# A change to a kernel

A Trainium2 kernel in raw Bass. Each change is traced through the code before it is run; then its result is given, and at the end why.

## The inputs

From the reference program:

~~~python
D_MODEL = 1024
BATCH = 1
SEQ = 128
DEPTH = 2
DEC_BATCH = 1
DEC_SEQ = 128
PAST_LEN = 128
GRID_W = 64
GLA_HEADS = 4
GLA_DK = 64
GLA_DV = 128
GLA_KEY = GLA_HEADS * GLA_DK
GLA_VAL = GLA_HEADS * GLA_DV
GLA_GATE_RANK = 16
GLA_GATE_NORM = 16.0
GLA_CHUNK = 64
CONV_CH = 256
CONV_WIDTH = 31
NA_HEADS = 4
NA_HD = 64
NA_DIM = NA_HEADS * NA_HD
NA_WIN_ROWS = 8
NA_WIN_COLS = 16
NA_QBLOCK = 16
NA_KBLOCK = NA_QBLOCK + NA_WIN_COLS
MIX_WIDTH = GLA_VAL + CONV_CH + NA_DIM
IN_SPLITS = (GLA_KEY, GLA_KEY, GLA_VAL, GLA_VAL, 2 * GLA_GATE_RANK, 2 * CONV_CH, NA_DIM, NA_DIM, NA_DIM)
IN_WIDTH = 2 * GLA_KEY + 2 * GLA_VAL + 2 * GLA_GATE_RANK + 2 * CONV_CH + 3 * NA_DIM
N_EXPERTS = 64
TOP_K = 8
N_GROUPS = 8
TOPK_GROUPS = 4
EXPERT_DIM = 256
SHARED_DIM = 256
ROUTED_SCALE = 2.5
MOE_BLOCK = 128
EPS = 1e-6
kernel_name = 'hybrid_gla_conv_natten_moe_diffusion_step'
~~~

The reference program's inputs, by name, type and shape:

~~~text
x_prompt: float32 [1, 128, 1024]
x_sample: float32 [1, 128, 1024]
state_gla: float32 [1, 2, 2, 4, 64, 128]
cache_na_k: float32 [1, 2, 4, 128, 64]
cache_na_v: float32 [1, 2, 4, 128, 64]
c: float32 [1, 1024]
c_ctx: float32 [1024]
w_ada: float32 [2, 1024, 6144]
b_ada: float32 [2, 6144]
norm_mix: float32 [2, 1024]
norm_ffn: float32 [2, 1024]
w_in: float32 [2, 1024, 2848]
gla_w_gate: float32 [2, 2, 16, 256]
gla_b_gate: float32 [2, 2, 256]
gla_out_norm: float32 [2, 128]
conv_dw: float32 [2, 31, 256]
conv_dw_b: float32 [2, 256]
conv_ln_g: float32 [2, 256]
conv_ln_b: float32 [2, 256]
conv_pw: float32 [2, 256, 256]
na_q_norm: float32 [2, 64]
na_k_norm: float32 [2, 64]
na_rpb: float32 [2, 4, 15, 31]
w_out: float32 [2, 1024, 1024]
router_w: float32 [2, 1024, 64]
router_bias: float32 [2, 64]
exp_w_gate: float32 [2, 64, 1024, 256]
exp_w_up: float32 [2, 64, 1024, 256]
exp_w_down: float32 [2, 64, 256, 1024]
sh_w_gate: float32 [2, 1024, 256]
sh_w_up: float32 [2, 1024, 256]
sh_w_down: float32 [2, 256, 1024]
~~~

## The kernel

This version passes the check below. Parts that the changes do not touch are left out, as marked.

~~~python
import concourse.bass as bass
from concourse import mybir
F32 = mybir.dt.float32
BF16 = mybir.dt.bfloat16
ALU = mybir.AluOpType
ACT = mybir.ActivationFunctionType
AX = mybir.AxisListType
P = 128
D = 1024
KT = D // P
DEPTH = 2
STREAMS = 2
HEADS = 4
DK = 64
DV = 128
PAIRS = HEADS // 2
RANK = 16
CONV_CH = 256
TAPS = 31
HALO = TAPS // 2
GRID_W = 64
WIN_ROWS = 8
WIN_COLS = 16
RPB_COLS = 2 * WIN_COLS - 1
RPB_HEAD = (2 * WIN_ROWS - 1) * RPB_COLS
IN_WIDTH = 2848
EXPERTS = 64
GROUPS = 8
PER_GROUP = EXPERTS // GROUPS
TOP_K = 8
TOP_GROUPS = 4
FF = 256
ROUTED_SCALE = 2.5
EPS = 1e-6
LEVELS = 7
NEVER = -1e30
SLOTS = 4
SLOT = 3 * KT * FF
ADA_CHUNKS = 12
ADA_FIRST = 4
IN_CHUNKS = [(1536, 544), (0, 512), (512, 512), (2080, 768), (1024, 512)]
OUT_CHUNKS = 2
PRE_SLOTS = 3
C_ADA = len(IN_CHUNKS)
C_OUT = C_ADA + ADA_CHUNKS
C_SH = C_OUT + OUT_CHUNKS
PRE = C_SH + 1
ADA_LATER = ADA_CHUNKS - ADA_FIRST
ADA_EARLY = 5
ADA_GLA = 9
UNITS_IN = [(0, 0, 2 * RANK, True, None)] + [(0, 2 * RANK + P * j, P, True, None) for j in range(4)]
# ... lines 52 to 55 left out
LAST_UNIT = [max(u for u, unit in enumerate(UNITS_IN) if unit[0] == c) for c in range(len(IN_CHUNKS))]
PROJ_BANKS = (2, 3, 6, 7)
STORES = 4
TILE = 32
WIDTHS = [(4,), (1, 1, 1, 1), (2, 2), (3, 1), (2, 2), (1, 1, 1, 1), (3, 1), (2, 2), (2, 2), (1, 1, 1, 1),
          (3, 1), (2, 2), (2, 2), (1, 1, 1, 1), (3, 1), (2, 2), (2, 2), (3, 1), (1, 1, 1, 1), (2, 2), (3, 1),
          (2, 1, 1), (2, 2), (3, 1), (2, 2), (1, 1, 1, 1)]
PASSES = len(WIDTHS)
WIDE = [sum(ws.count(w) for ws in WIDTHS) for w in range(5)]
def placed():
    at = {w: sum(WIDE[w + 1:]) for w in range(1, 5)}
    experts = []
    for ws in WIDTHS:
        first = 0
        experts.append([])
        for w in ws:
            experts[-1].append((at[w], first, w))
            at[w] += 1
            first += w
    return experts
PLACED = placed()
LOADED = [(p, r) for p, experts in enumerate(PLACED) for r, first, w in experts]
EXPERT_PASS = [p for p, r in LOADED]
assert sorted(r for p, r in LOADED) == list(range(EXPERTS)) and all(sum(ws) == P // TILE for ws in WIDTHS)
LEFT_ROUNDS = 2
R_DW, R_DWB, R_LNG, R_LNB, R_ON, R_QN, R_KN, R_END = 0, 31, 32, 33, 34, 35, 36, 37
SIGNALS = """x_loaded c_loaded const_set const_step matrices c_sig c_step first_in0 first_in1
# ... lines 83 to 93 left out
def rpb_window(rpb, layer, head, half):
    flat = rpb.rearrange("l h r c -> l (h r c)")
    first = head * RPB_HEAD + (WIN_ROWS - 2 + half) * RPB_COLS + (WIN_COLS - 1) - (GRID_W - 1)
    row = flat[layer, first:first + 1]
    ap = [list(d) for d in row.ap]
    return bass.AP(row.tensor, row.offset, [[1, GRID_W], [RPB_COLS, 2], [1, GRID_W]])
def expert_slot(e):
    return (e + 2) % SLOTS
def build(nc, A):
    def sb(name, shape, dt=F32):
        return nc.alloc_sbuf_tensor(name, shape, dt)
    s = {name: nc.alloc_semaphore(name) for name in SIGNALS}
    ring = sb("ring", [P, SLOTS, SLOT])
# ... lines 107 to 150 left out
        def __init__(self, base):
            self.base, self.at = base, 0
        def take(self, n):
            self.at += n
            return self.base[:, self.at - n:self.at]
# ... lines 156 to 174 left out
    E = h[:, :, :].rearrange("p s (l n) -> p s l n", n=P)
    X = hT[:, :, :].rearrange("p k n -> p (k n)").rearrange("p (b l n) -> p b l n", b=2, n=P)
# ... lines 177 to 188 left out
    Y = hTf[:, 0:D]
    tmf = tm[:].rearrange("p l n -> p (l n)")
    G = [tmf[:, 128 * b:128 * (b + 1)].bitcast(BF16).rearrange("p (s n) -> p s n", s=STREAMS)
         for b in range(2)]
    S = tmf[:, 384:640].rearrange("p (s n) -> p s n", s=STREAMS)
# ... lines 194 to 211 left out
    order_i = naf[0:EXPERTS, 1348:1412].bitcast(mybir.dt.int32)
# ... lines 213 to 216 left out
    ps = nc.alloc_psum_tensor("ps", [P, 8, 512], F32)
    def bank(b, lo=0, hi=512):
        return ps[:, b, lo:hi]
    const_steps = [0]
    def step(ins):
        const_steps[0] += 1
        ins.then_inc(s["const_step"], 1)
    def steps_done(eng):
        eng.wait_ge(s["const_step"], const_steps[0])
    def keep(view, cond, fill, base, pattern, mult):
        step(nc.gpsimd.affine_select(out=view, in_=view, compare_op=cond, fill=fill, base=base,
                                     pattern=pattern, channel_multiplier=mult))
    def number(view, pattern, base=0, mult=0):
        step(nc.gpsimd.iota(view, pattern, base=base, channel_multiplier=mult,
                            allow_small_or_imprecise_dtypes=True))
    def halves(lv):
        w = P >> (lv + 1)
        return ([t[:, lv, :].rearrange("p (b a r) -> p b a r", a=2, r=w)[:, :, a, :]
                 for t in (mf, mb, maskf, maskb)] for a in range(2))
    def ada_product(w, out):
        for kt in range(KT):
            for c in range(4):
                last = nc.tensor.matmul(out[32 * c:32 * (c + 1), :], cs[:, kt, :], w[:, kt, P * c:P * (c + 1)],
                                        start=(kt == 0), stop=(kt == KT - 1))
        return last
    def ada_weights(slot):
        return ring[:, slot, 0:KT * 512].rearrange("p (k n) -> p k n", k=KT)
    def ada_columns(which, n):
        return A["w_ada"][which, :, 512 * n:512 * (n + 1)].rearrange("(p k) n -> p k n", k=KT)
    def load_bias(eng, which, lo, hi, sem):
        for c in range(4):
            eng.dma_start(ada[32 * c + 2:32 * c + 3, lo:hi, :],
                          A["b_ada"][bass.ds(which, 1), :].rearrange("l (n c m) -> l n c m", c=4, m=P)[:, lo:hi, c, :])\
               .then_inc(sem, 16)
    CONSTANTS = ((cs, 0.0), (ident, 0.0), (flip, 0.0), (pick, 0.0), (mf, 1.0), (mb, 1.0), (suf, 1.0), (maskf, 1.0),
# ... lines 252 to 255 left out
    with nc.Block() as block:
        @block.gpsimd
        def _(pool):
            number(wanted[:], [[1, LEFT_ROUNDS * P]])
            number(expert_no[:], [[0, EXPERTS]], mult=1)
            pool.wait_ge(s["const_set"], len(CONSTANTS))
            keep(ident[:], ALU.not_equal, 1.0, 0, [[-1, P]], 1)
            keep(flip[:], ALU.not_equal, 1.0, -(P - 1), [[1, P]], 1)
            for c in range(4):
                for st in range(STREAMS):
                    keep(pick[:, c, st, :], ALU.not_equal, 1.0, -(32 * c + st), [[0, P]], 1)
            keep(mf[:, LEVELS, :], ALU.is_ge, 0.0, 0, [[1, P]], -1)
            keep(mb[:, LEVELS, :], ALU.is_ge, 0.0, 0, [[-1, P]], 1)
            keep(suf[:, 0, :], ALU.is_ge, 0.0, -1, [[-1, P]], 1)
            keep(suf[:, 1, :], ALU.is_ge, 0.0, -1, [[1, P]], -1)
            step(nc.gpsimd.memset(maskf[:, LEVELS, :], 0.0))
            rows = [maskr[64 * half:64 * half + 64, :].rearrange("p (r k) -> p r k", k=GRID_W) for half in range(2)]
            for half in range(2):
                steps_done(pool)
                keep(rows[half][:, :, 0:48], ALU.is_ge, NEVER, -(GRID_W - 1 - 8), [[0, 2], [1, 48]], 1)
            steps_done(pool)
            keep(tri8[:], ALU.is_ge, 0.0, -1, [[1, GROUPS], [-1, GROUPS]], 0)
            steps_done(pool)
            for c in range(4):
                for st in range(STREAMS):
                    keep(pick[:, c, st, :], ALU.not_equal, 1.0, -(32 * c + 2), [[0, P]], 1)
            keep(maskf[:, LEVELS, :], ALU.not_equal, 2.0, 0, [[-1, P]], 1)
            for half in range(2):
                steps_done(pool)
                keep(rows[half][:, :, 16:64], ALU.is_ge, NEVER, GRID_W - 1 + 7 - 16, [[0, 2], [-1, 48]], -1)
            steps_done(pool)
        @block.sync
        def _(sp):
            sp.dma_start(craw[:, 0, 0, :], A["c_ctx"].rearrange("(p k) -> p k", k=KT)).then_inc(s["c_loaded"], 16)
            sp.dma_start(craw[:, 0, 1, :], A["c"][0].rearrange("(p k) -> p k", k=KT)).then_inc(s["c_loaded"], 16)
            for n in range(ADA_FIRST):
                sp.dma_start(ada_weights(n), ada_columns(0, n)).then_inc(first_in[n], 16)
            for st, name in ((0, "x_prompt"), (1, "x_sample")):
                sp.dma_start(x[:, st, :], A[name][0]).then_inc(s["x_loaded"], 16)
            sp.wait_ge(s["x_loaded"], 32)
        @block.tensor
        def _(pe):
            pe.wait_ge(s["c_step"], 1)
            for n in range(ADA_FIRST):
                pe.wait_ge(first_in[n], 16)
                ada_product(ada_weights(n), ps[:, n, 0:P]).then_inc(s["first_done"], 1)
        @block.scalar
        def _(act):
            act.wait_ge(s["c_loaded"], 32)
            nc.scalar.activation(craw[:, 1], craw[:, 0], ACT.Sigmoid).then_inc(s["c_sig"], 1)
            for n in range(ADA_FIRST):
                act.wait_ge(s["first_done"], n + 1)
                nc.scalar.copy(ada[:, n, :], ps[:, n, 0:P]).then_inc(s["first_kept"], 1)
            act.wait_ge(s["first_kept"], ADA_FIRST)
            load_bias(act, 0, 0, ADA_FIRST, s["first_bias"])
            act.wait_ge(s["first_bias"], 64)
        @block.vector
        def _(dve):
            for t, val in CONSTANTS:
                nc.vector.memset(t[:], val).then_inc(s["const_set"], 1)
            dve.wait_ge(s["c_sig"], 1)
            dve.wait_ge(s["const_set"], 1)
            nc.vector.tensor_tensor(cs[:, :, 0:2].rearrange("p k s -> p s k"), craw[:, 0], craw[:, 1],
                                    ALU.mult).then_inc(s["c_step"], 1)
    def dma_in(eng, out, in_, sem):
        eng.dma_start(out, in_).then_inc(sem, 16)
    def pre_slot(n):
        return n % PRE_SLOTS
    def pre_loaded(eng, n):
        eng.wait_ge(chunk_in[pre_slot(n)], 16 * (n // PRE_SLOTS + 1))
    def load_gate_up(eng, slot, weights, sem):
        for j, w in enumerate(weights):
            dma_in(eng, slot[:, KT * FF * j:KT * FF * (j + 1)].rearrange("p (k n) -> p k n", k=KT),
                   w.rearrange("(p k) n -> p k n", k=KT), sem)
    def load_down(eng, slot, w, sem):
        dma_in(eng, slot[:, 2 * KT * FF:SLOT].rearrange("p (j n) -> p j n", j=2),
               w.rearrange("(p j) n -> p j n", j=2), sem)
    def gate_up(slot, k):
        return slot[:, 0:2 * KT * FF].rearrange("p (a k n) -> p a k n", a=2, k=KT)[:, :, k, :]
    def down(slot, j, half):
        return slot[:, 2 * KT * FF:SLOT].rearrange("p (j n) -> p j n", j=2)[:, j, 512 * half:512 * (half + 1)]
    def chunk_used(eng, n):
        if n < C_ADA:
            eng.wait_ge(s["proj_done"], LAST_UNIT[n] + 1)
        elif n < C_OUT:
            eng.wait_ge(s["ada_done"], n - C_ADA + 1)
        elif n < C_SH:
            eng.wait_ge(s["mix_shown"], 2 * (n - C_OUT + 1))
        else:
            eng.wait_ge(s["sh_done"], STREAMS)
    chunk_in = [s["chunk_in0"], s["chunk_in1"], s["chunk_in2"]]
    gate_in = [s["gate_in0"], s["gate_in1"], s["gate_in2"], s["gate_in3"]]
    down_in = [s["down_in0"], s["down_in1"], s["down_in2"], s["down_in3"]]
    N_SMALL, N_VEC, N_ATTN = 18, 8, 2 * HEADS + 2
    layers = nc.Fori(0, DEPTH)
    layer = layers.__enter__()
    following = (layer + 1) % DEPTH
    with nc.Block() as block:
        @block.sync
        def _(sp):
            dma_in(sp, gbc[:], A["norm_mix"][bass.ds(layer, 1), :].partition_broadcast(P)[:, 0, :], s["norm_in"])
            for n in range(PRE):
                if n >= PRE_SLOTS:
                    chunk_used(sp, n - PRE_SLOTS)
                slot = ring[:, pre_slot(n), :]
                sem = chunk_in[pre_slot(n)]
                if C_ADA <= n < C_OUT:
                    m = n - C_ADA
                    dma_in(sp, ada_weights(pre_slot(n)), ada_columns(layer, ADA_FIRST + m) if m < ADA_LATER else
                           ada_columns(following, m - ADA_LATER), sem)
                elif n < C_ADA:
                    c0, cw = IN_CHUNKS[n]
                    dma_in(sp, slot[:, 0:KT * cw].rearrange("p (k n) -> p k n", k=KT),
                           A["w_in"][layer, :, c0:c0 + cw].rearrange("(p k) n -> p k n", k=KT), sem)
                elif n < C_SH:
                    c0 = 512 * (n - C_OUT)
                    dma_in(sp, slot[:, 0:KT * 512].rearrange("p (k n) -> p k n", k=KT),
                           A["w_out"][layer, :, c0:c0 + 512].rearrange("(k p) n -> p k n", p=P), sem)
                else:
                    load_gate_up(sp, slot, [A[w][layer] for w in ("sh_w_gate", "sh_w_up")], s["shared_in"])
                    load_down(sp, slot, A["sh_w_down"][layer], s["shared_in"])
                if n == 1:
                    for r0, r1, name in ((R_DW, R_DWB, "conv_dw"),):
                        dma_in(sp, vec[r0:r1, :], A[name][layer], s["small_in"])
                    for r, name in ((R_DWB, "conv_dw_b"), (R_LNG, "conv_ln_g"), (R_LNB, "conv_ln_b")):
                        dma_in(sp, vec[r:r + 1, :], A[name][bass.ds(layer, 1), :], s["small_in"])
                    dma_in(sp, vec[R_ON:R_ON + 1, 0:DV], A["gla_out_norm"][bass.ds(layer, 1), :], s["small_in"])
                    dma_in(sp, vec[R_ON:R_ON + 1, DV:2 * DV], A["gla_out_norm"][bass.ds(layer, 1), :], s["small_in"])
                    for r, name in ((R_QN, "na_q_norm"), (R_KN, "na_k_norm")):
                        for j in range(CONV_CH // DK):
                            dma_in(sp, vec[r:r + 1, DK * j:DK * (j + 1)], A[name][bass.ds(layer, 1), :], s["vec_in"])
                    dma_in(sp, gk[:], A["na_k_norm"][bass.ds(layer, 1), :].partition_broadcast(P)[:, 0, :], s["small_in"])
                    for dr in range(2):
                        dma_in(sp, wg[RANK * dr:RANK * (dr + 1), 256 * dr:256 * (dr + 1)],
                               A["gla_w_gate"][layer, dr], s["small_in"])
                        dma_in(sp, wg[32:33, 256 * dr:256 * (dr + 1)],
                               A["gla_b_gate"][layer, dr:dr + 1, :], s["small_in"])
                        for e in range(2):
                            dma_in(sp, s0[DK * e:DK * (e + 1), dr, e::2, :],
                                   A["state_gla"][0, layer, dr, e::2].rearrange("h d v -> d h v"), s["small_in"])
                    dma_in(sp, wpw[:], A["conv_pw"][layer].rearrange("(c p) n -> p c n", p=P), s["small_in"])
                    dma_in(sp, wr[:], A["router_w"][layer].rearrange("(p k) n -> p k n", k=KT), s["small_in"])
                    dma_in(sp, rbias[:], A["router_bias"][bass.ds(layer, 1), :].partition_broadcast(P)[:, 0, :], s["small_in"])
                if n == C_ADA - 1:
                    sp.wait_ge(s["h_ready"], STREAMS)
                    dma_in(sp, gbc[:], A["norm_ffn"][bass.ds(layer, 1), :].partition_broadcast(P)[:, 0, :], s["norm_in"])
                if n == PRE_SLOTS:
                    for half in range(2):
                        for hh in range(HEADS):
                            sp.dma_start(
                                biasr[64 * half:64 * (half + 1), hh, :].rearrange("p (r k) -> p r k", k=GRID_W),
                                rpb_window(A["na_rpb"], layer, hh, half)).then_inc(s["attn_in"], 16)
                    for a, name in enumerate(("cache_na_k", "cache_na_v")):
                        dma_in(sp, kvc[:, a, :].rearrange("p (h d) -> p h d", h=HEADS),
                               A[name][0, layer].rearrange("h t d -> t h d"), s["attn_in"])
            sp.wait_ge(s["order_ready"], 1)
            def gate_up_free(k):
                slot = expert_slot(k)
                if k >= SLOTS:
                    sp.wait_ge(s["gu_done"], EXPERT_PASS[k - SLOTS] + 1)
                elif slot < PRE_SLOTS:
                    chunk_used(sp, max(n for n in range(PRE) if pre_slot(n) == slot))
                else:
                    sp.wait_ge(s["st_kept"], 1)
                    sp.wait_ge(s["go_ready"], STREAMS)
                    sp.wait_ge(s["stored"], 16 * STORES * (layer + 1))
            for p in range(PASSES):
                wave = [k for k in range(EXPERTS) if EXPERT_PASS[k] == p]
                e = {}
                for k in wave:
                    r = LOADED[k][1]
                    e[k] = sp.value_load(order_i[0:1, r:r + 1], min_val=0, max_val=EXPERTS - 1)
                    gate_up_free(k)
                    load_gate_up(sp, ring[:, expert_slot(k), :],
                                 [A[w][layer, bass.ds(e[k], 1)][0] for w in ("exp_w_gate", "exp_w_up")],
                                 gate_in[expert_slot(k)])
                for k in wave:
                    if k >= SLOTS:
                        sp.wait_ge(s["Y_shown"], 2 * EXPERT_PASS[k - SLOTS] + 2)
                    load_down(sp, ring[:, expert_slot(k), :], A["exp_w_down"][layer, bass.ds(e[k], 1)][0],
                              down_in[expert_slot(k)])
        def rsqrt_dve(dve, link, k, ss, v, r0, t, r, scale):
            nc.vector.tensor_scalar(v, ss, scale, EPS, ALU.mult, ALU.add).then_inc(s["var_ready"], 1)
            dve.wait_ge(s["root_ready"], k + 1)
            link(nc.vector.tensor_tensor(t, r0, r0, ALU.mult))
            link(nc.vector.tensor_tensor(t, t, v, ALU.mult))
            link(nc.vector.tensor_scalar(t, t, -0.5, 1.5, ALU.mult, ALU.add))
            link(nc.vector.tensor_tensor(r, r0, t, ALU.mult))
        def rsqrt_act(act, link, k, v, r0):
            act.wait_ge(s["var_ready"], k + 1)
            link(nc.scalar.activation(r0, v, ACT.Ln))
            nc.scalar.activation(r0, r0, ACT.Exp, scale=-0.5).then_inc(s["root_ready"], 1)
        def numbers(k, part):
            at, n = ((0, 2), (20, 16), (10, 2), (100, 4), (120, 4), (140, 2))[k]
            return sm[:, at + n * part:at + n * (part + 1)]
        N_IN, N_QK, N_CONV, N_GLA, N_FFN = 0, 1, 2, 3, 5
        conv_mean = sm[:, 150:152]
        mx = sm[:, 152:160]
        p_sum = sm[:, 160:168]
        p_inv = sm[:, 168:176]
        def decayed(eng, tt, g):
            st, a, dr = g // 4, g // 2 % 2, g % 2
            eng.wait_ge(s["E_ready"], g + 1)
            if g >= 2:
                eng.wait_ge(s["pair_shown"], 2 * (g - 1))
            q_, k_ = (t[:, a, P * st:P * (st + 1)] for t in (qT, kT))
            for lv in range(LEVELS):
# ... lines 463 to 470 left out
        def ada_bank(m):
            return bank(m % 2 if m < ADA_EARLY else 4 + m % 2 if m < ADA_GLA else 5, 0, P)
        @block.tensor
        def _(pe):
            mm = nc.tensor.matmul
            def show(n, st, b):
                for c in range(4):
                    last = mm(bank(b, P * c, P * (c + 1)), pick[:, c, st, :], ada[:, n, :], start=True, stop=True)
                return last
            def modulation(k):
                for st in range(STREAMS):
                    for half in range(2):
                        show(6 * k + 2 + half, st, 4 * st + half)
                    for half in range(2):
                        last = show(6 * k + half, st, 4 * st + 2 + half)
                    last.then_inc(s["mod_shown"], 1)
            def turn_h(k):
                for st in range(STREAMS):
                    pe.wait_ge(s["h_ready"], STREAMS * k + st + 1)
                    ht = h[:, st, :].rearrange("t (p k) -> t k p", k=KT)
                    for kt in range(KT):
                        last = nc.tensor.transpose(bank(4 * st + kt // 4, P * (kt % 4), P * (kt % 4 + 1)),
                                                   ht[:, kt, :], ident[:])
                    last.then_inc(s["hT_shown"], 1)
            def ada_step(m):
                pre_loaded(pe, C_ADA + m)
                if m == 0:
                    pe.wait_ge(s["la_ready"], STREAMS)
                elif m == ADA_EARLY + 1:
                    pe.wait_ge(s["cat_conv"], 1)
                elif m > ADA_GLA:
                    pe.wait_ge(s["ada_kept"], m)
                elif m != ADA_EARLY and m > 1:
                    pe.wait_ge(s["ada_kept"], m - 1)
                ada_product(ada_weights(pre_slot(C_ADA + m)), ada_bank(m)).then_inc(s["ada_done"], 1)
            modulation(0)
            turn_h(0)
            pe.wait_ge(s["hT_ready"], STREAMS)
            for u, (c, c0, w, by_channel, st) in enumerate(UNITS_IN):
# ... lines 510 to 513 left out
                cw = IN_CHUNKS[c][1]
                wt = ring[:, pre_slot(c), 0:KT * cw].rearrange("p (k n) -> p k n", k=KT)[:, :, c0:c0 + w]
                b = PROJ_BANKS[u % len(PROJ_BANKS)]
                for kt in range(KT):
# ... lines 518 to 609 left out
            def decays(g):
                st, a, dr = g // 4, g // 2 % 2, g % 2
                if g:
                    pe.wait_ge(s["E_ready"], g)
                m = (mf, mb)[dr]
                for b in range(2):
                    last = mm(bank(b), la[:, st, dr, P * a:P * (a + 1)],
                              m[:, 4 * b:4 * (b + 1), :].rearrange("p l n -> p (l n)"), start=True, stop=True)
                last.then_inc(s["decay_shown"], 1)
# ... lines 619 to 672 left out
            def mix(half, st, tiles):
                w = ada_weights(pre_slot(C_OUT + half))
                for kt in tiles:
                    last = mm(bank(PROJ_BANKS[2 * half + st]), cat[:, kt, P * st:P * (st + 1)], w[:, kt, :],
                              start=(kt == HEADS), stop=(kt == HEADS - 1))
                return last
            for half in range(2):
                pre_loaded(pe, C_OUT + half)
                if half == 1:
                    pe.wait_ge(s["st_kept"], 1)
                for st in range(STREAMS):
                    mix(half, st, range(HEADS, KT))
            for st in range(STREAMS):
                pe.wait_ge(s["go_ready"], st + 1)
                for hh in range(HEADS):
                    last = nc.tensor.transpose(bank(st, P * hh, P * (hh + 1)), gg[:, st, P * hh:P * (hh + 1)], ident[:])
# ... lines 689 to 744 left out
            def gather(X_bank, onehot, half):
                for k in range(KT // 2):
                    for st in range(STREAMS):
                        for part in range(3):
                            last = mm(bank(X_bank, P * k, P * (k + 1)), hs[:, part, st, KT // 2 * half + k, :],
                                      onehot[:, st],
                                      start=(st == 0 and part == 0), stop=(st == STREAMS - 1 and part == 2))
                return last
            def tiles(p):
                k0 = EXPERT_PASS.index(p)
                return [(TILE * (first + i), expert_slot(k0 + c))
                        for c, (r, first, w) in enumerate(PLACED[p]) for i in range(w)]
            def gate_up_pass(b, tiles):
                for kt in range(KT):
                    for first, slot in tiles:
                        last = mm(ps[first:first + TILE, 4, :], X_e[:, b, kt, first:first + TILE],
                                  gate_up(ring[:, slot, :], kt), start=(kt == 0), stop=(kt == KT - 1))
                return last
            def turn_weights():
                for st in range(STREAMS):
                    nc.tensor.transpose(bank(5, FF + P * st, FF + P * (st + 1)),
                                        S[:, st], ident[:])
            def turn_acts():
                a_in = acts[:, 0, :].rearrange("t (p j) -> t j p", j=2)
                for j in range(2):
                    last = nc.tensor.transpose(bank(5, P * j, P * (j + 1)), a_in[:, j, :], ident[:])
                return last
            def down_pass(tiles, half):
                for j in range(2):
                    for first, slot in tiles:
                        last = mm(ps[first:first + TILE, 7, :], turn[:, P * j + first:P * j + first + TILE],
                                  down(ring[:, slot, :], j, half), start=(j == 0), stop=(j == 1))
                return last
            def scatter():
                for st in range(STREAMS):
                    for half in range(2):
                        last = mm(bank(2 * st + half), turn[:, FF + P * st:FF + P * (st + 1)],
                                  Y[:, 512 * half:512 * (half + 1)], start=False, stop=False, skip_group_check=True)
                return last
# ... lines 784 to 798 left out
                        last = mm(bank(2 * st + half), sh_actT[:, st, P * j:P * (j + 1)], down(shared, j, half),
                                  start=False, stop=False, skip_group_check=True)
                last.then_inc(s["sh_done"], 1)
            for p in range(PASSES):
                q = p % 2
                used = [EXPERT_PASS.index(p) + c for c in range(len(PLACED[p]))]
                for k in used:
                    pe.wait_ge(gate_in[expert_slot(k)], 32 * (k // SLOTS + 1))
                pe.wait_ge(s["X_kept"], 2 * p + 2)
                gate_up_pass(q, tiles(p)).then_inc(s["gu_done"], 1)
                if p:
                    pe.wait_ge(s["Y_kept"], 2 * p)
                    scatter().then_inc(s["scattered"], 1)
                pe.wait_ge(s["S_ready"], p + 1)
                turn_weights()
                pe.wait_ge(s["act_done"], p + 1)
                turn_acts().then_inc(s["turned"], 1)
                if p + 1 < PASSES:
                    pe.wait_ge(s["G_ready"], p + 2)
                    gather(6, G[1 - q], 0).then_inc(s["X_shown"], 1)
                for k in used:
                    pe.wait_ge(down_in[expert_slot(k)], 16 * (k // SLOTS + 1))
                pe.wait_ge(s["turn_kept"], p + 1)
                down_pass(tiles(p), 0).then_inc(s["Y_shown"], 1)
                if p + 1 < PASSES:
                    pe.wait_ge(s["X_kept"], 2 * p + 3)
                    gather(6, G[1 - q], 1).then_inc(s["X_shown"], 1)
                pe.wait_ge(s["Y_kept"], 2 * p + 1)
                down_pass(tiles(p), 1).then_inc(s["Y_shown"], 1)
            pe.wait_ge(s["Y_kept"], 2 * PASSES)
            scatter().then_inc(s["scattered"], 1)
            left_any = pe.value_load(any_left_i[0:1, 0:1], min_val=0, max_val=STREAMS * P)
            with pe.If(left_any > 0):
                pe.wait_ge(s["scattered"], PASSES)
                pe.sem_inc(s["left_done"], 1)
                left_tiles = [(TILE * i, 0) for i in range(P // TILE)]
                with pe.Fori(0, EXPERTS) as k:
                    tokens = pe.value_load(left_i[0:1, bass.ds(k, 1)], min_val=0, max_val=STREAMS * P)
                    for r in range(LEFT_ROUNDS):
                        m = k * LEFT_ROUNDS + r + 1
                        with pe.If(tokens > P * r):
                            pe.wait_ge(s["left_G"], m)
                            gather(6, G[0], 0).then_inc(s["left_Xs"], 1)
# ... lines 842 to 862 left out
        def _(act):
            count = [0]
            def link(ins):
                count[0] += 1
                ins.then_inc(s["act_step"], 1)
                act.wait_ge(s["act_step"], count[0])
            def two(b):
                return ps[:, b:b + 2, :].rearrange("p b n -> p (b n)")
            def squares(k):
                for st in range(STREAMS):
                    if k == N_FFN:
                        act.wait_ge(s["x_mid"], 3 + st)
                    last = nc.scalar.activation(h[:, st, :], x[:, st, :], ACT.Square,
                                                accum_out=numbers(k, 0)[:, st:st + 1])
                last.then_inc(s["square_done"], 1)
            def keep_hT(k):
                for st in range(STREAMS):
                    act.wait_ge(s["hT_shown"], STREAMS * k + st + 1)
                    nc.scalar.copy(hT[:, :, P * st:P * (st + 1)], two(4 * st).rearrange("p (k n) -> p k n", n=P))\
                      .then_inc(s["hT_ready"], 1)
            squares(0)
            rsqrt_act(act, link, N_IN, numbers(N_IN, 1), numbers(N_IN, 2))
            def keep_ada(m):
                act.wait_ge(s["ada_done"], m + 1)
                nc.scalar.copy(ada[:, (ADA_FIRST + m) % ADA_CHUNKS, :], ada_bank(m)).then_inc(s["ada_kept"], 1)
            keep_hT(0)
            for u, (c, c0, w, by_channel, st) in enumerate(UNITS_IN):
# ... lines 890 to 892 left out
                if u == 0:
                    last = nc.scalar.copy(lrT[0:2 * RANK, :], ps[0:2 * RANK, b, 0:STREAMS * P])
                elif c == 0:
                    last = nc.scalar.copy(ci[:, u - 1, :], wide)
                elif c == 1 and u < 7:
                    last = nc.scalar.mul(qT[:, u - 5, :], wide, float(DK) ** -0.5)
                elif c == 1:
                    last = nc.scalar.copy(kT[:, u - 7, :], wide)
                else:
# ... lines 902 to 976 left out
            act.wait_ge(s["X_ready"], 8)
            nc.scalar.copy(hflat[0:DK, 0:1024], ps[0:DK, 6:8, :].rearrange("p b n -> p (b n)")).then_inc(s["st_kept"], 1)
            for st in range(STREAMS):
                rsqrt_act(act, link, N_GLA + st, numbers(N_GLA + st, 1), numbers(N_GLA + st, 2))
# ... lines 981 to 984 left out
            act.wait_ge(s["bias_next"], 64)
            act.wait_ge(s["stored"], layer * (16 * STORES) + 16 * STORES)
            squares(N_FFN)
            rsqrt_act(act, link, N_FFN, numbers(N_FFN, 1), numbers(N_FFN, 2))
# ... lines 989 to 1011 left out
            def keep_X(b, half):
                return nc.scalar.copy(X_e[:, b, KT // 2 * half:KT // 2 * (half + 1), :],
                                      bank(6).rearrange("p (k n) -> p k n", n=P))
# ... lines 1015 to 1023 left out
            for p in range(PASSES):
                act.wait_ge(s["gu_done"], p + 1)
                act.wait_ge(s["sh_act"], STREAMS)
                nc.scalar.activation(silu[:, 0, :], bank(4, 0, FF), ACT.Silu).then_inc(s["silu_done"], 1)
# ... lines 1028 to 1062 left out
        def _(dve):
            count = [0]
            def link(ins):
                count[0] += 1
                ins.then_inc(s["dve_step"], 1)
                dve.wait_ge(s["dve_step"], count[0])
            tt, ts, stt = nc.vector.tensor_tensor, nc.vector.tensor_scalar, nc.vector.scalar_tensor_tensor
            def two(b):
                return ps[:, b:b + 2, :].rearrange("p b n -> p (b n)")
            tmflat = tm[:].rearrange("p l n -> p (l n)")
            def modulate(k, norm):
                dve.wait_ge(s["square_done"], k + 1)
                rsqrt_dve(dve, link, norm, *[numbers(norm, j) for j in range(5)], 1.0 / D)
                dve.wait_ge(s["norm_in"], 16 * (k + 1))
                for st in range(STREAMS):
                    dve.wait_ge(s["mod_shown"], STREAMS * k + st + 1)
                    link(stt(out=tmflat, in0=two(4 * st), scalar=1.0, in1=gbc[:], op0=ALU.add, op1=ALU.mult))
                    link(stt(out=h[:, st, :], in0=x[:, st, :], scalar=numbers(norm, 4)[:, st:st + 1], in1=tmflat,
                             op0=ALU.mult, op1=ALU.mult))
                    tt(h[:, st, :], h[:, st, :], two(4 * st + 2), ALU.add).then_inc(s["h_ready"], 1)
# ... lines 1083 to 1175 left out
            for st in range(STREAMS):
# ... lines 1177 to 1185 left out
                g4 = gg[:, st, :].rearrange("p (h n) -> p h n", n=DV)
                tt(g4, g4, t4, ALU.mult).then_inc(s["go_ready"], 1)
            dve.wait_ge(s["go_ready"], STREAMS)
            for half in range(2):
                for st in range(STREAMS):
# ... lines 1191 to 1249 left out
            dve.wait_ge(s["sorted_shown"], 1)
            nc.vector.tensor_copy(order_i, ps[0:EXPERTS, 7, 256:256 + EXPERTS]).then_inc(s["order_ready"], 1)
            link(nc.vector.tensor_copy(load, ps[0:EXPERTS, 7, 320:320 + EXPERTS]))
            link(tt(load, load, caps[0:EXPERTS, :], ALU.subtract))
# ... lines 1254 to 1260 left out
            def runs(p):
                out = []
                for r, first, w in PLACED[p]:
                    if out and out[-1][0] + out[-1][3] == r and out[-1][2] == w:
                        out[-1][3] += 1
                    else:
                        out.append([r, first, w, 1])
                return [(r, TILE * first, TILE * w, n) for r, first, w, n in out]
            def spread(t, r, cap, n):
                return t[:, :, r:r + n].unsqueeze(3).broadcast_to([P, STREAMS, n, cap])
            def onehot(out, p):
                for r, first, cap, n in runs(p):
                    last = tt(out[:, :, first:first + n * cap].rearrange("p s (n c) -> p s n c", n=n),
                              wanted[:, 0:cap].unsqueeze(1).unsqueeze(1).broadcast_to([P, STREAMS, n, cap]),
                              spread(place, r, cap, n), ALU.is_equal)
                return last
            def weigh(hot, p):
                for r, first, cap, n in runs(p):
                    last = tt(S[:, :, first:first + n * cap].rearrange("p s (n c) -> p s n c", n=n),
                              hot[:, :, first:first + n * cap].rearrange("p s (n c) -> p s n c", n=n),
                              spread(gate, r, cap, n), ALU.mult)
                return last
# ... lines 1283 to 1291 left out
            for p in range(PASSES):
                dve.wait_ge(s["silu_done"], p + 1)
                tt(acts[:, 0, :], silu[:, 0, :], bank(4, FF, 2 * FF), ALU.mult).then_inc(s["act_done"], 1)
                dve.wait_ge(s["Y_shown"], 2 * p + 1)
                nc.vector.tensor_copy(Y[:, 0:512], bank(7)).then_inc(s["Y_kept"], 1)
                if p + 1 < PASSES:
                    dve.wait_ge(s["G_ready"], p + 2)
                    weigh(G[(p + 1) % 2], p + 1).then_inc(s["S_ready"], 1)
                if p + 2 < PASSES:
                    dve.wait_ge(s["S_ready"], p + 1)
                    onehot(G[p % 2], p + 2).then_inc(s["G_ready"], 1)
                dve.wait_ge(s["Y_shown"], 2 * p + 2)
                nc.vector.tensor_copy(Y[:, 512:1024], bank(7)).then_inc(s["Y_kept"], 1)
            left_any = dve.value_load(any_left_i[0:1, 0:1], min_val=0, max_val=STREAMS * P)
            with dve.If(left_any > 0):
# ... lines 1307 to 1309 left out
                with dve.Fori(0, EXPERTS) as k:
                    tokens = dve.value_load(left_i[0:1, bass.ds(k, 1)], min_val=0, max_val=STREAMS * P)
                    for r in range(LEFT_ROUNDS):
                        m = k * LEFT_ROUNDS + r + 1
                        with dve.If(tokens > P * r):
# ... lines 1315 to 1318 left out
                            dve.wait_ge(s["left_hot"], m)
                            tt(S, G[0], gate[:, :, bass.ds(k, 1)].broadcast_to([P, STREAMS, P]), ALU.mult)\
                              .then_inc(s["left_G"], 1)
                            dve.wait_ge(s["left_silu"], m)
# ... lines 1323 to 1337 left out
        @block.gpsimd
        def _(pool):
            with pool.If(layer < 1):
                for lv in range(LEVELS):
                    w = P >> (lv + 1)
# ... lines 1343 to 1352 left out
                    step(nc.gpsimd.memset(late[3], 0.0))
                steps_done(pool)
                for lv in range(LEVELS):
                    w = P >> (lv + 1)
# ... lines 1357 to 1365 left out
                    keep(early[3], ALU.is_ge, 0.0, 2 * w - 1, blocks_up, -1)
                steps_done(pool)
                pool.sem_inc(s["matrices"], 1)
            with pool.Else():
                pool.sem_inc(s["matrices"], 1)
            pool.wait_ge(s["attn_in"], 16 * N_ATTN)
            nc.gpsimd.tensor_tensor(biasr, biasr, maskr[:].unsqueeze(1).broadcast_to([P, HEADS, P]), ALU.add)\
              .then_inc(s["bias_ready"], 1)
            pool.wait_ge(s["small_in"], 16 * N_SMALL)
            pool.wait_ge(s["nq_ready"], 1)
            nc.gpsimd.tensor_tensor(kco.rearrange("p (h d) -> p h d", h=HEADS),
                                    nq[:, 0, 256:512].rearrange("p (h d) -> p h d", h=HEADS),
                                    gk[:].unsqueeze(1).broadcast_to([P, HEADS, DK]), ALU.mult).then_inc(s["kco_ready"], 1)
            pool.wait_ge(s["kco_ready"], 1)
            dma_in(pool, A["new_cache_na_k"][0, layer].rearrange("h t d -> t h d"),
                   kco.rearrange("p (h d) -> p h d", h=HEADS), s["stored"])
            dma_in(pool, A["new_cache_na_v"][0, layer].rearrange("h t d -> t h d"),
                   nax[:, 0, 512:768].rearrange("p (h d) -> p h d", h=HEADS), s["stored"])
            pool.wait_ge(s["pv_shown"], 1)
            pool.wait_ge(s["X_ready"], 1)
            for g in range(1, 8):
                decayed(pool, nc.gpsimd.tensor_tensor, g)
            pool.wait_ge(s["st_kept"], 1)
            for dr in range(2):
                dma_in(pool, A["new_state_gla"][0, layer, dr].rearrange("h d v -> d h v"),
                       hflat[0:DK, 512 * dr:512 * (dr + 1)].rearrange("p (h v) -> p h v", h=HEADS), s["stored"])
            pool.wait_ge(s["stored"], layer * (16 * STORES) + 16 * STORES)
            pool.wait_ge(s["hT_shown"], 2 * STREAMS)
            for part, kept, left in ((0, "hs1", "rest1"), (1, "hs2", "rest2")):
                for st in range(STREAMS):
                    pool.wait_ge(s[kept], st + 1)
                    nc.gpsimd.tensor_tensor(h[:, st, :].rearrange("t (n k) -> t k n", k=KT),
                                            h[:, st, :].rearrange("t (n k) -> t k n", k=KT), hs[:, part, st],
                                            ALU.subtract).then_inc(s[left], 1)
    with nc.Block() as block:
        @block.gpsimd
        def _(pool):
            for name in SIGNALS:
                if name not in ("stored", "const_step", "x_loaded", "c_sig", "c_step", "y_out", "c_loaded", "const_set",
                                "first_in0", "first_in1", "first_in2", "first_in3", "first_done", "first_kept",
                                "first_bias"):
                    pool.sem_clear(s[name])
    layers.__exit__(None, None, None)
    with nc.Block() as block:
        @block.sync
        def _(sp):
            sp.dma_start(A["y_prompt"][0], x[:, 0, :]).then_inc(s["y_out"], 16)
            sp.dma_start(A["y_sample"][0], x[:, 1, :]).then_inc(s["y_out"], 16)
            sp.wait_ge(s["y_out"], 32)
_INS = ["x_prompt", "x_sample", "state_gla", "cache_na_k", "cache_na_v", "c", "c_ctx", "w_ada", "b_ada", "norm_mix",
        "norm_ffn", "w_in", "gla_w_gate", "gla_b_gate", "gla_out_norm", "conv_dw", "conv_dw_b", "conv_ln_g",
        "conv_ln_b", "conv_pw", "na_q_norm", "na_k_norm", "na_rpb", "w_out", "router_w", "router_bias", "exp_w_gate",
        "exp_w_up", "exp_w_down", "sh_w_gate", "sh_w_up", "sh_w_down"]
_OUTS = [("y_prompt", (1, 128, 1024)), ("y_sample", (1, 128, 1024)), ("new_state_gla", (1, 2, 2, 4, 64, 128)),
         ("new_cache_na_k", (1, 2, 4, 128, 64)), ("new_cache_na_v", (1, 2, 4, 128, 64))]
def kernel(**inputs):
    import numpy as _np
    import concourse.bacc as _bacc
    from concourse.bass_utils import run_bass_kernel_spmd as _run
    nc = _bacc.Bacc("TRN2", target_bir_lowering=False, num_devices=1)
    arrays, tensors = {}, {}
    for name in _INS:
        a = _np.ascontiguousarray(inputs[name])
        arrays[f"in_{name}"] = a
        tensors[name] = nc.dram_tensor(f"in_{name}", a.shape, F32, kind="ExternalInput").ap()
    for name, shape in _OUTS:
        tensors[name] = nc.dram_tensor(f"out_{name}", shape, F32, kind="ExternalOutput").ap()
# ... lines 1433 to 1436 left out
~~~

## The check

Each version is built for the chip and then run in the instruction-level simulator with its race detector on. The run must end, and the outputs must be finite and agree with the reference within bounds. A version can fail by a data race, a semaphore race, a deadlock, NaN or inf, wrong values, a read of memory that it has not written, or a refusal by the build. The simulator fills memory that was never written with NaN and refuses most reads of bytes that still belong to an earlier tile. The race detector takes semaphore waits and drains, with what follows from them, as order. Queue order serves between TensorE's matmuls and transposes, except in the row-tile case below; on another engine it does not order a compute instruction's write after an earlier compute instruction's read, whatever the distance. It also counts as data races, when nothing orders them, two engines on one PSUM bank and 32-partition quadrant, reads included; two matmuls from different row tiles of one tiling mode into one bank and quadrant; and two Pool instructions in which different Q7 cores both read or both write the same 16 partitions, the cores being counted from each operand's start partition. A wait on an engine's compute instruction covers its earlier compute instructions. Most reads of SBUF or PSUM bytes last written under another tensor's name are refused, padding included.

## Change 1, to the kernel above

~~~diff
--- before.py
+++ after.py
@@ -343,6 +343,13 @@
             eng.wait_ge(s["mix_shown"], 2 * (n - C_OUT + 1))
         else:
             eng.wait_ge(s["sh_done"], STREAMS)
+    def slot_first_free(eng, slot):
+        if slot < PRE_SLOTS:
+            chunk_used(eng, max(n for n in range(PRE) if pre_slot(n) == slot))
+        else:
+            eng.wait_ge(s["st_kept"], 1)
+            eng.wait_ge(s["go_ready"], STREAMS)
+            eng.wait_ge(s["stored"], 16 * STORES * (layer + 1))
     chunk_in = [s["chunk_in0"], s["chunk_in1"], s["chunk_in2"]]
     gate_in = [s["gate_in0"], s["gate_in1"], s["gate_in2"], s["gate_in3"]]
     down_in = [s["down_in0"], s["down_in1"], s["down_in2"], s["down_in3"]]
@@ -409,31 +416,18 @@
                         dma_in(sp, kvc[:, a, :].rearrange("p (h d) -> p h d", h=HEADS),
                                A[name][0, layer].rearrange("h t d -> t h d"), s["attn_in"])
             sp.wait_ge(s["order_ready"], 1)
-            def gate_up_free(k):
-                slot = expert_slot(k)
-                if k >= SLOTS:
-                    sp.wait_ge(s["gu_done"], EXPERT_PASS[k - SLOTS] + 1)
-                elif slot < PRE_SLOTS:
-                    chunk_used(sp, max(n for n in range(PRE) if pre_slot(n) == slot))
-                else:
-                    sp.wait_ge(s["st_kept"], 1)
-                    sp.wait_ge(s["go_ready"], STREAMS)
-                    sp.wait_ge(s["stored"], 16 * STORES * (layer + 1))
             for p in range(PASSES):
                 wave = [k for k in range(EXPERTS) if EXPERT_PASS[k] == p]
-                e = {}
                 for k in wave:
                     r = LOADED[k][1]
-                    e[k] = sp.value_load(order_i[0:1, r:r + 1], min_val=0, max_val=EXPERTS - 1)
-                    gate_up_free(k)
+                    e = sp.value_load(order_i[0:1, r:r + 1], min_val=0, max_val=EXPERTS - 1)
+                    if k >= SLOTS:
+                        sp.wait_ge(s["gu_done"], EXPERT_PASS[k - SLOTS] + 1)
+                    else:
+                        slot_first_free(sp, expert_slot(k))
                     load_gate_up(sp, ring[:, expert_slot(k), :],
-                                 [A[w][layer, bass.ds(e[k], 1)][0] for w in ("exp_w_gate", "exp_w_up")],
+                                 [A[w][layer, bass.ds(e, 1)][0] for w in ("exp_w_gate", "exp_w_up")],
                                  gate_in[expert_slot(k)])
-                for k in wave:
-                    if k >= SLOTS:
-                        sp.wait_ge(s["Y_shown"], 2 * EXPERT_PASS[k - SLOTS] + 2)
-                    load_down(sp, ring[:, expert_slot(k), :], A["exp_w_down"][layer, bass.ds(e[k], 1)][0],
-                              down_in[expert_slot(k)])
         def rsqrt_dve(dve, link, k, ss, v, r0, t, r, scale):
             nc.vector.tensor_scalar(v, ss, scale, EPS, ALU.mult, ALU.add).then_inc(s["var_ready"], 1)
             dve.wait_ge(s["root_ready"], k + 1)
@@ -1397,6 +1391,16 @@
                     nc.gpsimd.tensor_tensor(h[:, st, :].rearrange("t (n k) -> t k n", k=KT),
                                             h[:, st, :].rearrange("t (n k) -> t k n", k=KT), hs[:, part, st],
                                             ALU.subtract).then_inc(s[left], 1)
+            pool.wait_ge(s["order_ready"], 1)
+            for k in range(EXPERTS):
+                r = LOADED[k][1]
+                e = pool.value_load(order_i[0:1, r:r + 1], min_val=0, max_val=EXPERTS - 1)
+                if k >= SLOTS:
+                    pool.wait_ge(s["Y_shown"], 2 * EXPERT_PASS[k - SLOTS] + 2)
+                else:
+                    slot_first_free(pool, expert_slot(k))
+                load_down(pool, ring[:, expert_slot(k), :], A["exp_w_down"][layer, bass.ds(e, 1)][0],
+                          down_in[expert_slot(k)])
     with nc.Block() as block:
         @block.gpsimd
         def _(pool):
~~~

### Trace

1. Hunks in order.
- Hunk 1 adds `slot_first_free(eng, slot)`: waits through `chunk_used` for slots 0 to 2, and on `st_kept`, `go_ready`, `stored` for slot 3.
- Hunk 2, SP queue: removes `gate_up_free` and the dict `e`. Gate/up loads keep `gate_in`. The routed experts' `load_down` calls leave SP, together with the wait on `Y_shown`.
- Hunk 3, Pool queue, after the `hs`/`rest` subtractions: wait `order_ready`, then for 64 experts a `value_load` of `order_i`, a wait, and `load_down` into columns 4096 to 6143 of the ring slot, counting `down_in`.

2. Names and constants. `C_ADA` = 5, `C_OUT` = 17, `C_SH` = 19, `PRE` = 20. `slot_first_free` is defined before `layer = layers.__enter__()`, but it is called after it, so the closure finds `layer`. It calls `chunk_used`, defined above it. Pool already evaluates `layer * (16 * STORES) + 16 * STORES`, so the expression in the `stored` wait is usable on that engine.

3. First uses of the slots. `expert_slot(k)` is (k+2)%4: k=0 slot 2, k=1 slot 3, k=2 slot 0, k=3 slot 1. The last chunks are: slot 0, n=18, `mix_shown` ≥ 4; slot 1, n=19, `sh_done` ≥ 2; slot 2, n=17, `mix_shown` ≥ 2. Pool now makes exactly these waits. The shared expert's down weights occupy the same columns of slot 1, and `down(shared, j, half)` precedes the `sh_done` increment. That read is covered for k=3.

4. Waits lost with the removed SP order. Pass 0 has one expert (k=0), and pass 1 has four (k=1..4). Before, down load 1 followed all gate/up waits of that wave: `mix_shown` 4, `sh_done` 2, and `gu_done` ≥ 1 for k=4. Now down load 1 has `order_ready`, `mix_shown` ≥ 2 (from k=0), `st_kept`, `go_ready` 2 and `stored`. Could something in the upper third of slot 3 still be in use? The old gate/up load of k=1 already entered slot 3 with the same three waits, and the list of tenants it guards (state, gated output, stores) belongs to the mixer. `order_ready` comes at the end of routing, and routing follows the second modulation. A shared-expert temporary in those columns would be exposed; the aliases are left out, and no printed line places one there.

5. Down loads 2 and 3 likewise lose `gu_done` ≥ 1. Slots 0 and 1 hold chunks 18 and 19 last. PE's waits on their loads, followed by the reads that increment `mix_shown` and `sh_done`, also order the earlier DMA writes before Pool's new ones.

6. Reuse. For k=4, slot 2, Pool waits `Y_shown` ≥ 2·0+2 = 2. PE increments once per `down_pass` half, so 2 means both halves of pass 0 have read slot 2. k=5, 6, 7 and 8 wait on passes 1, 1, 1, 1, value 4. The last, k=63, reuses k=59's slot after that pass's second half. Each count is monotone from one engine, and Pool's threshold is the one SP had. The lost implied `gu_done` wait does not matter: down columns are disjoint from the gate/up columns 0 to 4095.

7. Gate/up on SP without `Y_shown`. For k=4 SP waits `gu_done` ≥ 1 and writes columns 0 to 4095 of slot 2. PE may still be reading columns 4096 up in `down_pass`. The regions are disjoint, as they already were when gate/up went first. SP can run further ahead than before, but every reuse still waits on its own slot's last `gate_up_pass`. `gate_in` cannot mix two generations: PE waits 32·(k//4+1) before the pass that raises `gu_done`.

8. `down_in` counting. Two DMAs of one slot in flight could fill each other's count. Is that possible here? PE waits `16 * (k // SLOTS + 1)` before the down pass of k, and Pool issues k+4 only after that pass's `Y_shown`. So one DMA per semaphore is in flight, and each value 16, 32, ..., 256 is settled. SWDGE posts from all 16 engines, and the full 16 means landed, as the Trainium skill's DMA page states.

9. Deadlock. Pool issues in k order, a wait for k depends on the pass of k-4, and that pass needs down loads only of its own experts. A pass holds at most four, so k cannot share a pass with k-4; all loads needed are earlier in Pool's queue. k=3's `sh_done` is raised by PE before pass 0 and needs no routed down load. Does anything wait on a Pool instruction placed after this loop? The block ends there, and `rest1`/`rest2` are incremented before it. Pool's entry waits (`hs1`, `hs2`, `order_ready`) depend on nothing that Pool issues in this loop. No cycle appears.

10. `order_i`. DVE writes it with `tensor_copy(order_i, ...)`, incrementing `order_ready`; Pool waits ≥ 1 before its first `value_load`. A write under the reads during passes would equally strike SP's loads. Could the leftover branch overwrite it while Pool is late? Its DVE part follows the last `Y_shown` wait, and pass 25 needs `down_in` of k=60..63, issued after their `value_load`s. The next layer is behind the block's end.

11. Legality on Pool. The transfer is plain fp32 DRAM to SBUF, 128 partitions, 8 KiB each, with no transpose and no PSUM. The source offset is dynamic, and Pool already issues DMAs indexed by `layer`. SWDGE descriptor writing may be delayed by DVE's 2-port modes, which costs time only. Outstanding down loads never exceed four, so no large descriptor backlog forms.

12. Clearing. `down_in` is cleared by Pool in the next block. PE's last pass waits 16·16 = 256 on all four slots (k=60..63, pass 25), so every increment is observed before the block ends. `order_ready` gains a Pool waiter, but that waiter is in the earlier block too.

13. The leftover path reads slot 0 again; its loader is left out. Pool's last write to slot 0 is k=62, awaited by PE before `left_done` is raised, so a loader that follows `left_done` is ordered.

14. Weighing. The riskiest new access is down load k=1 into slot 3, earlier than before; it is closed by the `st_kept`, `go_ready`, `stored` waits together with `order_ready` and `mix_shown` ≥ 2. The remaining doubt is a hidden alias there, which would give a data race. No certain fault was found, and the forecast is a pass.

Verdict before the run: it passes the check (chance of passing: 83 in 100).

### Result

The version failed with a semaphore race.

~~~text
SemaphoreRace: Pool (I-9150) drains, which waits for semaphore $129 down_in2 to reach 512, the software DGE's count for the DMAs it queued on it, but the semaphore is at 256 after being decremented or cleared without a dma_reset: on hardware Pool is still waiting (dma_reset the semaphore before clearing it).
~~~

## Trying a fix

The message says that Pool's drain expects `down_in2` at 512, the software DGE's count, while it stands at 256. Slot 2 serves k = 0, 4, ..., 60: 16 loads of 16, so 256 per layer and 512 after two. The loop over `SIGNALS` clears `down_in2` after the first layer, but the DGE's count goes on. The change's `load_down(pool, ...)` set this off by moving these DMAs from SP to Pool; step 12 checked only that the increments were observed. All four `down_in` semaphores share the fault. A repair must keep count and semaphore equal, as `stored` does: it is left uncleared and waited on with `layer`. PE's wait is the only printed threshold on `down_in`, so it needs 256 more per layer.

~~~diff
--- before.py
+++ after.py
@@ -812,5 +812,5 @@
                     gather(6, G[1 - q], 0).then_inc(s["X_shown"], 1)
                 for k in used:
-                    pe.wait_ge(down_in[expert_slot(k)], 16 * (k // SLOTS + 1))
+                    pe.wait_ge(down_in[expert_slot(k)], layer * (16 * EXPERTS // SLOTS) + 16 * (k // SLOTS + 1))
                 pe.wait_ge(s["turn_kept"], p + 1)
                 down_pass(tiles(p), 0).then_inc(s["Y_shown"], 1)
@@ -1406,5 +1406,6 @@
         def _(pool):
             for name in SIGNALS:
-                if name not in ("stored", "const_step", "x_loaded", "c_sig", "c_step", "y_out", "c_loaded", "const_set",
+                if name not in ("stored", "down_in0", "down_in1", "down_in2", "down_in3",
+                                "const_step", "x_loaded", "c_sig", "c_step", "y_out", "c_loaded", "const_set",
                                 "first_in0", "first_in1", "first_in2", "first_in3", "first_done", "first_kept",
                                 "first_bias"):
~~~

Each semaphore now ends the layers at 256 and 512, equal to the queued count, and PE's thresholds run from 16 to 256 and from 272 to 512. The new risks are 64 waits on PE with a value computed from `layer`, and a left-out wait on `down_in` that still expects a cleared count. The failing run had already queued the second layer's loads, which speaks against an earlier hidden race. A pass is likely. Chance of passing: 88 in 100.

The patched version passed the check.

The run confirms that Pool's drain is satisfied and that PE's thresholds over both layers pass the check; the patched version was not run on a chip. It cures the fault: the four semaphores run on with the software DGE's counts, and PE's printed wait follows them. Whether a left-out line also waits on `down_in` cannot be read here. Pool's down loads stay on Pool, and the patch adds no wait. The four semaphores end at 512 instead of 0. Neither hunk was run alone.

## Why change 1 failed

By the message, the software DGE keeps its own count of what it queued on a semaphore, a drain on Pool waits for the semaphore to reach that count, and a clear without a `dma_reset` leaves the count where it was. That rule decides the case.

Before the change SP filled `down_in`, so no software DGE count stood behind the clear. On the message's word Pool would still be waiting on a chip; not run.

The trace in hindsight. Step 12 went wrong. It said "PE's last pass waits 16·16 = 256 on all four slots" and took the clear to be safe. That arithmetic holds, but it only orders the increments before the clear. It did not ask what changes when the issuing queue becomes Pool.

The printed code held the clue: Pool's printed DMAs before the change count on `stored`, which the exclusion list keeps out of the clear, and which is waited on as `layer * (16 * STORES) + 16 * STORES`. `gate_in` and `chunk_in`, filled from SP, are cleared.

Step 8 counted values up to 256 within one layer and did not follow the second trip of `nc.Fori(0, DEPTH)`. The patched version extends that count to the second layer. Step 11 named SWDGE but weighed only legality, descriptor writing and backlog. Step 14 was wrong to put the remaining doubt in a hidden alias of slot 3; the run reported no data race there.

To carry over. When DMAs on the Pool queue count on a semaphore, check whether it is cleared or decremented anywhere without a `dma_reset`; the software DGE's count carries on across that. Either let the semaphore run on and make its waits cumulative over the loop's trips, or `dma_reset` it before the clear, as the message asks.
